# A change to a kernel

A Trainium2 kernel in raw Bass. Each change is traced through the code before it is run; then its result is given, and at the end why.

## The inputs

From the reference program:

~~~python
D_MODEL = 1024
BATCH = 1
SEQ = 256
DEPTH = 2
CHUNK = 64
Q_BLOCK = 128
SSD_HEADS = 16
SSD_HEAD_DIM = 64
SSD_INNER = SSD_HEADS * SSD_HEAD_DIM
SSD_GROUPS = 2
SSD_STATE = 128
SSD_CONV = 4
SSD_CONV_DIM = SSD_INNER + 2 * SSD_GROUPS * SSD_STATE
SB_HEADS = 8
SB_HEAD_DIM = 64
SB_WIDTH = SB_HEADS * SB_HEAD_DIM
MLA_HEADS = 8
MLA_Q_RANK = 256
MLA_KV_RANK = 128
MLA_NOPE = 64
MLA_ROPE = 32
MLA_V = 64
ROPE_THETA = 10000.0
FOX_HEADS = 8
FOX_HEAD_DIM = 64
FOX_WIDTH = FOX_HEADS * FOX_HEAD_DIM
EVEN_IN = SSD_INNER + SSD_CONV_DIM + SSD_HEADS + 3 * SB_WIDTH
EVEN_OUT = SSD_INNER + SB_WIDTH
ODD_IN = MLA_Q_RANK + MLA_KV_RANK + MLA_ROPE + 3 * FOX_WIDTH + FOX_HEADS
ODD_OUT = MLA_HEADS * MLA_V + FOX_WIDTH
MOE_GROUPS = 4
MOE_EXPERTS_PER_GROUP = 4
MOE_EXPERTS = MOE_GROUPS * MOE_EXPERTS_PER_GROUP
MOE_TOP_K = 2
MOE_FF = 256
DEEPNORM_ALPHA = (2.0 * DEPTH) ** 0.25
DEEPNORM_BETA = (8.0 * DEPTH) ** -0.25
LN_EPS = 1e-5
RMS_EPS = 1e-6
N_EVEN = (DEPTH + 1) // 2
def setup_inputs(seed=0):
    out = dict(first_inputs(seed))
    for name, value in second_inputs(seed + 1).items():
        if name != "x":
            out[name + "_2"] = value
    return out
def setup_inputs(seed=0):
    import zlib
    import numpy as np
    out = dict(_drawn_inputs(seed))
    spreads = {}
    factors = {'ev_d_skip': 6.202,
     'ev_norm_g': 2.96,
     'od_q_norm_g': 8.0,
     'od_kv_norm_g': 8.0,
     'moe_b_group': 8.0,
     'moe_b_expert': 4.306,
     'l1_da_q_norm_2': 3.183,
     'l1_da_k_norm_2': 3.714,
     'l1_da_lambda_q1_2': 2.964,
     'l1_da_lambda_q2_2': 3.185,
     'l1_da_subln_2': 3.279,
     'l1_moe_norm_2': 3.969}
    for name, (base, spread) in spreads.items():
        noise = np.random.default_rng([zlib.crc32(name.encode()), seed]).standard_normal(out[name].shape)
        drawn = base * np.exp(spread * noise) if base else spread * noise
        out[name] = __import__('jax').numpy.asarray(drawn.astype(out[name].dtype))
    for name, factor in factors.items():
        out[name] = (out[name] * factor).astype(out[name].dtype)
    return out
~~~

## The kernel

This version passes the check below. Parts that the changes do not touch are left out, as marked.

~~~python
import math
import numpy as np
import concourse.bass as bass
from concourse import mybir
F32 = mybir.dt.float32
F32R = mybir.dt.float32r
I32 = mybir.dt.int32
ALU = mybir.AluOpType
ACT = mybir.ActivationFunctionType
AX = mybir.AxisListType.X
P = 128
D = 1024
S = 256
T = S // P
DC = D // P
# ... lines 16 to 28 left out
SG_W = 2 * D
# ... lines 30 to 33 left out
BLK = 256
MOE_E, MOE_GRP = 16, 4
MOE2_E, MOE2_FF = 8, 3584
DENSE_FF = 2816
# ... lines 38 to 49 left out
def build(nc, w, out):
    sems = {}
    def sem(name):
        if name not in sems:
            sems[name] = nc.alloc_semaphore(name)
        return sems[name]
    def sb(name, shape, dt=F32):
        return nc.alloc_sbuf_tensor(name, shape, dt).ap()
    h = sb("h", [P, T, D])
# ... lines 59 to 61 left out
    ffw_d = sb("ffw_d", [P, 2, BLK // P, D])
    pieces = sb("pieces", [P, PSLOTS, PW])
    norm_vec = sb("norm_vec", [P, 2 * D])
# ... lines 65 to 78 left out
    psum = [nc.alloc_psum_tensor(f"bank{i}", [P, 512], F32).ap() for i in range(8)]
# ... lines 80 to 130 left out
    def rows(mat, k):
        return piece(mat[512 * k:512 * (k + 1), :].rearrange("(p c) n -> p c n", c=4), [P, 4, D])
# ... lines 133 to 168 left out
    for k, t in enumerate(("ev", "m0", "od", "m1", "sg", "ff", "da", "m2")):
        PHASE[t] = k
    FIRST_U = {"mla": 0, "fox": MLA_H, "dat": MLA_H + FOX_H}
    ROUTER = {"m0": 0, "m1": 1, "m2": 2}
# ... lines 173 to 188 left out
    def vlink(ins, *also):
# ... lines 190 to 192 left out
        for s in also:
            nc.vector.sem_inc(s, 1)
    V = nc.vector
    arena_used = []
    def minus_abs(dst, x):
        return V.scalar_tensor_tensor(out=dst, in0=x, scalar=-1.0, in1=x, op0=ALU.mult, op1=ALU.min)
# ... lines 199 to 242 left out
    def rsqrt_vector(x, dst, n):
        roots["asked"] += 1
        V.sem_inc(sem("root_asked"), 1)
# ... lines 246 to 251 left out
    def layer_norm():
# ... lines 253 to 258 left out
        for j in range(T):
            vlink(V.tensor_scalar(h[:, j, :], h[:, j, :], moments[:, j, 0:1], rstd[:, j:j + 1], ALU.subtract, ALU.mult))
            vlink(V.tensor_tensor(h[:, j, :], h[:, j, :], norm_vec[:, 0:D], ALU.mult))
            vlink(V.tensor_tensor(h[:, j, :], h[:, j, :], norm_vec[:, D:2 * D], ALU.add))
# ... lines 263 to 276 left out
    def to_features_vector(t, gain=None):
        for b in range(DC // 2):
# ... lines 279 to 282 left out
            else:
                ins = V.tensor_tensor(xT[:, 2 * b:2 * b + 2, :], src, over(gain[:, 2 * b:2 * b + 2], 2, S), ALU.mult)
            vlink(ins, *([sem("xt_ready")] if b == DC // 2 - 1 else []))
    def project_tensor(pe, t, plan):
        pe.wait_ge(sem("xt_ready"), PHASE[t] + 1)
        for n, (_, kind, g, cols) in enumerate(plan):
# ... lines 289 to 293 left out
            for half in range(2):
# ... lines 295 to 299 left out
                else:
                    for m in range(2):
                        m0 = (2 * half + m) * P
                        for c in range(DC):
                            last = nc.tensor.matmul(bank[:, m * S:(m + 1) * S], wt[:, c, m0:m0 + P], xT[:, c, :],
# ... lines 305 to 332 left out
    def out_vector(t, mixT, n_pieces, scale, gain=None):
        for g in range(2 * n_pieces):
# ... lines 335 to 338 left out
            if gain is not None and k < gain.shape[1]:
                ins = V.tensor_tensor(dst, src, over(gain[:, k, c0:c0 + 2], 2, S), ALU.mult)
# ... lines 341 to 344 left out
        for j in range(T):
            for half in range(2):
                hv = h[:, j, half * 512:(half + 1) * 512]
                vlink(V.scalar_tensor_tensor(out=hv, in0=hv, scalar=scale, in1=psum[2 * j + half],
                                             op0=ALU.mult, op1=ALU.add))
    TRI = [(0, 0), (1, 0), (1, 1)]
    def attention_tensor(pe, t, units, logits, probs, probsT, value, dv):
        U0 = FIRST_U[t]
        for u in range(units + 2):
            if u < units:
# ... lines 355 to 357 left out
            if 1 <= u <= units:
# ... lines 359 to 374 left out
    def attention_scalar(act, t, units, scale, masked, nbias, probs, sums, probsT):
        U0 = FIRST_U[t]
        for u in range(units + 1):
            if u < units:
# ... lines 379 to 385 left out
            if u >= 1:
# ... lines 387 to 390 left out
                nc.scalar.copy(probsT[:, v % 2, :, :], psum[2 + v % 2][:, 0:3 * P].rearrange("p (i t) -> p i t", i=3))\
                    .then_inc(sem("at_probst"), 1)
    def attention_vector(t, units, scale, mask_of, masked, nbias, sums, write):
        U0 = FIRST_U[t]
        for u in range(units + 1):
            if u < units:
# ... lines 397 to 411 left out
    def setup_gpsimd(pool):
# ... lines 413 to 422 left out
        def select(m, op, fill, cm, step, base=0):
            return g.affine_select(out=m, in_=m, compare_op=op, fill=fill, base=base, pattern=[[step, P]],
# ... lines 425 to 427 left out
        select(above, ALU.is_gt, 0.0, 1, -1)
        select(atleast, ALU.is_ge, 0.0, 1, -1)
        for i in (0, 2):
            select(mask_causal[:, i, :], ALU.is_ge, NEG, 1, -1)
            select(mask_strict[:, i, :], ALU.is_gt, NEG, -1, 1)
# ... lines 433 to 441 stand in the diff
            if a is not None:
# ... lines 443 to 448 stand in the diff
    xp = xp_flat.rearrange("p (c t) -> p c t", c=CONV_C)
    xc = ca(CONV_C, S)
    sbq, sbk, sbv = ca(4, S), ca(4, S), ca(T, SB_W)
    xs_tok, xdt = ca(T, SSD_INNER), ca(T, SSD_INNER)
    ev_mix = ca(T, SSD_INNER + SB_W)
# ... lines 454 to 467 left out
    def even_tensor(pe):
# ... lines 469 to 498 left out
        for s in range(9):
            if s < 8:
                j, q = divmod(s, 4)
# ... lines 502 to 508 left out
            if s >= 1:
                j, q = divmod(s - 1, 4)
# ... lines 511 to 552 left out
    def even_scalar(act):
        A = nc.scalar
        n = 0
        for n, (name, _, _, _) in enumerate(even_pieces):
            full_wait(act, "ev", 0, n)
            b0 = psum[2 * (n % 3)]
            if name == "z":
                A.activation(zs[:, 0, n * 512:(n + 1) * 512], b0, ACT.Silu).then_inc(sem("bank0_read"), 1)
            elif name == "xbc":
                c = 4 * (n - 2)
                A.copy(xp[:, c:c + 2, 3:], b0.rearrange("p (c t) -> p c t", c=2)).then_inc(sem("bank0_read"), 1)
            elif name == "dt":
                A.copy(dt_raw[:, 0, :], b0[:, 0:SSD_H]).then_inc(sem("bank0_read"), 1)
            elif name == "q":
                A.mul(sbq[:, 0:2, :], b0.rearrange("p (c t) -> p c t", c=2), HD ** -0.5)\
                    .then_inc(sem("bank0_read"), 1)
            elif name == "k":
                A.copy(sbk[:, 0:2, :], b0.rearrange("p (c t) -> p c t", c=2)).then_inc(sem("bank0_read"), 1)
            else:
                A.copy(sbv[:, 0, :], b0).then_inc(sem("bank0_read"), 1)
# ... lines 573 to 586 left out
        A.copy(state[:, 0:512], psum[0])
        A.copy(state[:, 512:1024], psum[1]).then_inc(sem("ev_state"), 1)
# ... lines 589 to 611 left out
    def even_vector(dve):
# ... lines 613 to 646 left out
        vlink(V.scalar_tensor_tensor(out=dt, in0=dt_raw, scalar=0.0, in1=dt_e, op0=ALU.max, op1=ALU.add))
        dve.wait_ge(sem("ev_a_exp"), 1)
        vlink(V.scalar_tensor_tensor(out=da, in0=dt, scalar=-1.0, in1=over(a_neg, 1, T), op0=ALU.mult, op1=ALU.mult),
              sem("ev_da_ready"))
        for n in range(5):
            dve.wait_ge(sem("ev_tok_turned"), n + 1)
            if n < 4:
                k, j = divmod(n, 2)
# ... lines 655 to 668 left out
        for s in range(9):
            if s < 8:
                j, q = divmod(s, 4)
# ... lines 672 to 675 left out
            if s >= 1:
                j, q = divmod(s - 1, 4)
# ... lines 678 to 700 left out
        for s in range(SB_H + 2):
            if s >= 2:
# ... lines 703 to 709 left out
                vlink(V.tensor_tensor(sb_w[:, v % 2], sb_w[:, v % 2], cv, ALU.subtract))
# ... lines 711 to 729 left out
        dve.sem_inc(sem("phase_done"), 1)
# ... lines 731 to 736 left out
    def plain(size):
        at = carved[0]
        carved[0] += size
        assert carved[0] <= ARENA
        return arena[:, at:at + size]
    GU_PIECES, DOWN_PIECES = DC // 2, BLK // P
    gu_hi, gu_lo = parts("gu_hi", DC, 2 * BLK), parts("gu_lo", DC, 2 * BLK)
# ... lines 744 to 750 stand in the diff
    junk_row = arena[:, carved[0]:carved[0] + D]
    hidT_hi, hidT_lo = parts("hidt_hi", 2, 2, P), parts("hidt_lo", 2, 2, P)
    pick_t = parts("pick_t", T, P)
    pick_r = parts("pick_r", T, P)
    normed = arena[:, carved[0]:carved[0] + T * D].rearrange("p (j d) -> p j d", j=T)
    yg_hi, yg_lo = parts("yg_hi", D), parts("yg_lo", D)
    xg_hi, xg_lo = parts_at("xg_hi", xt_at, DC, P), parts_at("xg_lo", xt_at + 4 * DC * P, DC, P)
    ov_x = pieces[:, 0, 0:DC * P].rearrange("p (c t) -> p c t", c=DC)
    ov_y = pieces[:, 0, DC * P:DC * P + D]
# ... lines 760 to 764 left out
    row_gate = tiny(4)
    SLOTS = P
    FFS = {"m0": (0, 0, 0, MOE_GRP, 4), "m1": (16, 16, 4, MOE_GRP, 4), "ff": (32, 32, 8, 1, DENSE_FF // BLK),
           "m2": (43, 54, 8, MOE2_E, MOE2_FF // BLK)}
    FF_PHASE = {"m0": 0, "m1": 1, "ff": 2, "m2": 3}
# ... lines 770 to 776 stand in the diff
            pe.sem_inc(sem(name), CREDIT)
        pe.sem_inc(sem("gu_piece"), GU_USED)
        pe.sem_inc(sem("down_piece"), DOWN_USED)
    def make_step(t, u, i, c):
        b0, s0, _, _, nb = FFS[t]
        if t == "ff":
            blk = b0 + c // 2
            return {"s": s0 + 4 * i + c, "G": blk + 2 * i, "slot": blk % 2, "uses": blk // 2 + i + 1, "par": c % 2,
                    "col": None, "tile": c % 2, "first": isinstance(i, int) and i == 0 and c < 2}
        return {"s": s0 + nb * u + 2 * i + c, "G": b0 + nb * u + 2 * i + c, "slot": (b0 + c) % 2,
                "uses": (b0 + c) // 2 + nb // 2 * u + i + 1, "par": c % 2, "col": (2 * i + c if nb == 4 else 0), "tile": 0,
                "first": isinstance(i, int) and i == 0 and c == 0, "q": FFS[t][2] + u}
    def middle(eng, t, u, fn, peel=False):
        nb = FFS[t][4]
        period, n = (4, 2 * nb) if t == "ff" else (2, nb)
        loops = (n - 2) // period
        def run(i):
            for c in range(1, period + 1):
                fn(make_step(t, u, i, c), make_step(t, u, i, c - 1), make_step(t, u, i, c + 1))
        if loops == 1:
            run(0)
        else:
            if peel:
                run(0)
            with eng.Fori(1 if peel else 0, loops) as i:
                run(i)
        last = make_step(t, u, loops, 1)
        fn(last, make_step(t, u, loops, 0), None)
        return last
    def units(eng, t, unit):
        n = FFS[t][3]
        with eng.Fori(0, n - 1) as u:
            unit(u, False)
        unit(n - 1, True)
    def three_products(bank, a, b, start, stop):
        (a_hi, a_lo), (b_hi, b_lo) = a, b
        nc.tensor.matmul(bank, a_lo, b_hi, start=start, stop=False)
        nc.tensor.matmul(bank, a_hi, b_lo, start=False, stop=False)
        return nc.tensor.matmul(bank, a_hi, b_hi, start=False, stop=stop)
    def gate_up_tensor(pe, st, x, pair):
        if pair == 0:
            pe.wait_ge(sem("hid_done"), st["s"] - 1 + CREDIT)
        for k in (2 * pair, 2 * pair + 1):
            pe.wait_ge(sem("gu_split"), GU_PIECES * st["G"] + k + 1 + GU_CREDIT)
# ... lines 821 to 823 left out
    def turn_tensor(pe, st):
        pe.wait_ge(sem("hid_done"), st["s"] + 1 + CREDIT)
        for f in range(2):
            at = st["par"] * BLK + f * P
            last = nc.tensor.transpose(psum[2][:, at:at + P], hid[:, st["par"], f * P:(f + 1) * P], ident)
        last.then_inc(sem("hid_turned"), 1)
# ... lines 830 to 836 stand in the diff
                                      (hidT_hi[:, st["par"], f, :], hidT_lo[:, st["par"], f, :]),
                                      (dn_hi[:, f, cols], dn_lo[:, f, cols]), st["first"] and f == 0, final and f == 1)
            last.then_inc(sem("down_piece"), 1)
    def gather_matmuls():
        for c in range(DC):
# ... lines 842 to 847 left out
    def gather_tensor(pe, q):
        pe.wait_ge(sem("pick_ready"), q + 1)
        if not (isinstance(q, int) and q == 0):
            pe.wait_ge(sem("scatter_read"), 4 * (q - 1) + CREDIT)
# ... lines 852 to 860 left out
    def scatter_tensor(pe, q):
        pe.wait_ge(sem("yg_split"), q + 1)
        for k in range(4):
            j, half = divmod(k, 2)
            for part, src in enumerate((yg_lo, yg_hi)):
                last = nc.tensor.matmul(psum[SCATTER_BANKS[k]], pick_r[:, j, :], src[:, half * 512:(half + 1) * 512],
                                        start=(part == 0), stop=(part == 1))
            last.then_inc(sem("scattered"), 1)
    def ff_begin_tensor(pe, t, phase, route):
        pe.wait_ge(sem("phase_done"), phase)
        src = h
        if t in ("ff", "m2"):
            pe.wait_ge(sem("normed"), PHASE[t] - 3)
            src = tok if t == "m2" else normed
# ... lines 875 to 891 left out
    def dense_tensor(pe):
        ff_begin_tensor(pe, "ff", 5, None)
# ... lines 894 to 897 left out
        def step(st, prev, following):
            gate_up_tensor(pe, st, x_of(st), 0)
            turn_tensor(pe, prev)
            gate_up_tensor(pe, st, x_of(st), 1)
            down_tensor(pe, prev, following is None)
        first = make_step("ff", 0, 0, 0)
        gate_up_tensor(pe, first, x_of(first), 0)
        gate_up_tensor(pe, first, x_of(first), 1)
        last = middle(pe, "ff", 0, step, True)
        turn_tensor(pe, last)
        down_tensor(pe, last, True)
    def moe_tensor(pe, t, phase, route):
        ff_begin_tensor(pe, t, phase, route)
        q0 = FFS[t][2]
        def x(c):
            return xg_hi[:, c, :], xg_lo[:, c, :]
        def first_step(u, q):
            pe.wait_ge(sem("rows_split"), 2 * q + 2)
            st = make_step(t, u, 0, 0)
            gate_up_tensor(pe, st, x, 0)
            gate_up_tensor(pe, st, x, 1)
        def step(st, prev, following):
            gate_up_tensor(pe, st, x, 0)
            turn_tensor(pe, prev)
            gate_up_tensor(pe, st, x, 1)
            if prev["first"]:
                pe.wait_ge(sem("scatter_read"), 4 * prev["q"] + CREDIT)
            down_tensor(pe, prev)
        def unit(u, final):
            q = q0 + u
            last = middle(pe, t, u, step, True)
            turn_tensor(pe, last)
            if not final:
                gather_tensor(pe, q + 1)
                pe.wait_ge(sem("pickr_ready"), q + 1)
                permute_tensor(pe, sem("permuted"))
            down_tensor(pe, last, True)
            if not final:
                first_step(u + 1, q + 1)
            scatter_tensor(pe, q)
        pe.wait_ge(sem("tok_ready"), ROUTER[t] + 1)
        gather_tensor(pe, q0)
        pe.wait_ge(sem("first_gates"), ROUTER[t] + 1)
        permute_tensor(pe, sem("permuted"))
        first_step(0, q0)
        units(pe, t, unit)
        overflow_tensor(pe, t)
    def gu_hi_scalar(act, blk, ks):
        for k in ks:
            if k == 0:
                act.wait_ge(sem(f"gu_landed{blk['slot']}"), 32 * blk["uses"])
            act.wait_ge(sem("gu_piece"), GU_PIECES * (blk["s"] - 1) + k + 1 + GU_USED)
            nc.scalar.copy(gu_hi[:, 2 * k:2 * k + 2, :], ffw_gu[:, blk["slot"], 2 * k:2 * k + 2, :])\
                .then_inc(sem("gu_hi_ready"), 1)
    def down_hi_scalar(act, blk, f):
        if f == 0:
            act.wait_ge(sem(f"down_landed{blk['slot']}"), 16 * blk["uses"])
        act.wait_ge(sem("down_piece"), DOWN_PIECES * (blk["s"] - 1) + f + 1 + DOWN_USED)
        nc.scalar.copy(dn_hi[:, f, :], ffw_d[:, blk["slot"], f, :]).then_inc(sem("down_hi_ready"), 1)
    def silu_scalar(act, st):
        act.wait_ge(sem("gu_piece"), GU_PIECES * (st["s"] + 1) + GU_USED)
        act.wait_ge(sem("hid_done"), st["s"] - 1 + CREDIT)
        nc.scalar.activation(silu_buf[:, st["par"], :], psum[st["par"]][:, 0:BLK], ACT.Silu).then_inc(sem("silu_done"), 1)
    def hidt_hi_scalar(act, st):
        act.wait_ge(sem("hid_turned"), st["s"] + 1)
        act.wait_ge(sem("down_piece"), DOWN_PIECES * (st["s"] - 1) + DOWN_USED)
        nc.scalar.copy(hidT_hi[:, st["par"]].rearrange("p f t -> p (f t)"),
                       psum[2][:, st["par"] * BLK:(st["par"] + 1) * BLK]).then_inc(sem("hidt_hi_ready"), 1)
    def rows_hi_scalar(act, q):
        for k in range(2):
            act.wait_ge(sem("gathered"), 2 * q + k + 1)
            nc.scalar.copy(xg_hi[:, 4 * k:4 * k + 4, :].rearrange("p c t -> p (c t)"), psum[5 + k])\
                .then_inc(sem("rows_hi_ready"), 1)
    def sums_hi_scalar(act, q, last):
        act.wait_ge(sem("scattered"), 4 * q + CREDIT)
# ... lines 973 to 979 stand in the diff
            act.wait_ge(sem("normed"), PHASE[t] - 3)
        if t == "ff":
            act.wait_ge(sem("xt_ready"), PHASE[t] + 1)
            for j in range(T):
                nc.scalar.copy(xt_hi[:, 4 * j:4 * j + 4, :], xT[:, 4 * j:4 * j + 4, :]).then_inc(sem("xt_hi_ready"), 1)
        elif t != "m2":
            for j in range(T):
                ins = nc.scalar.copy(tok[:, j, :], h[:, j, :])
            ins.then_inc(sem("tok_ready"), 1)
            act.wait_ge(sem("xt_turned"), DC // 2 * (PHASE[t] + 1))
# ... lines 990 to 999 stand in the diff
            def step(st, prev, following):
                if st["tile"]:
                    if following is not None:
                        gu_hi_scalar(act, following, (0, 1))
                    hidt_hi_scalar(act, prev)
                    if following is not None:
                        gu_hi_scalar(act, following, (2,))
                    silu_scalar(act, st)
                    if following is not None:
                        gu_hi_scalar(act, following, (3,))
                else:
                    hidt_hi_scalar(act, prev)
                    silu_scalar(act, st)
                    down_hi_scalar(act, st, 0)
                    down_hi_scalar(act, st, 1)
            first = make_step(t, 0, 0, 0)
            gu_hi_scalar(act, first, (0, 1, 2, 3))
            silu_scalar(act, first)
            down_hi_scalar(act, first, 0)
            down_hi_scalar(act, first, 1)
            hidt_hi_scalar(act, middle(act, t, 0, step))
            return
# ... lines 1022 to 1028 stand in the diff
                if nxt is not None:
                    gu_hi_scalar(act, nxt, (0, 1))
                hidt_hi_scalar(act, prev)
                if nxt is not None:
                    gu_hi_scalar(act, nxt, (2,))
                silu_scalar(act, st)
                if nxt is not None:
                    gu_hi_scalar(act, nxt, (3,))
                down_hi_scalar(act, st, 0)
                down_hi_scalar(act, st, 1)
            last = middle(act, t, u, step)
            hidt_hi_scalar(act, last)
            if not final:
# ... lines 1042 to 1054 stand in the diff
        for k in ks:
# ... lines 1056 to 1064 stand in the diff
        dve.wait_ge(sem("silu_done"), st["s"] + 1)
        up = psum[st["par"]][:, BLK:2 * BLK]
        if st["col"] is None:
            ins = V.tensor_tensor(hid[:, st["par"], :], silu_buf[:, st["par"], :], up, ALU.mult)
        else:
            ins = V.scalar_tensor_tensor(out=hid[:, st["par"], :], in0=silu_buf[:, st["par"], :],
                                         scalar=row_gate[:, st["col"]:st["col"] + 1], in1=up, op0=ALU.mult, op1=ALU.mult)
        ins.then_inc(sem("hid_done"), 1)
    def hidt_lo_vector(dve, st):
        dve.wait_ge(sem("hidt_hi_ready"), st["s"] + 1)
        rest(hidT_lo[:, st["par"]].rearrange("p f t -> p (f t)"), psum[2][:, st["par"] * BLK:(st["par"] + 1) * BLK],
             hidT_hi[:, st["par"]].rearrange("p f t -> p (f t)")).then_inc(sem("hidt_split"), 1)
    def pick_vector(dve, t, u, q):
        if not (isinstance(q, int) and q == 0):
            dve.wait_ge(sem("pick_ready"), q)
        V.tensor_copy(unit_row, row_of[:, :, bass.ds(u, 1)].rearrange("p j a -> p (j a)")).then_inc(sem("unit_picked"), 1)
        if isinstance(u, int) and u == 0:
            V.sem_inc(sem("unit_picked"), 1)
        else:
            cols = gates[:, :, bass.ds(4 * u, 4)] if t != "m2" else gates[:, :, bass.ds(u, 4)]
# ... lines 1085 to 1089 left out
    def rows_lo_vector(dve, q):
        for k in range(2):
            dve.wait_ge(sem("rows_hi_ready"), 2 * q + k + 1)
            rest(xg_lo[:, 4 * k:4 * k + 4, :].rearrange("p c t -> p (c t)"), psum[5 + k],
                 xg_hi[:, 4 * k:4 * k + 4, :].rearrange("p c t -> p (c t)")).then_inc(sem("rows_split"), 1)
    def row_gate_vector(dve, q, s):
# ... lines 1096 to 1116 stand in the diff
            def step(st, prev, following):
                if st["tile"]:
                    if following is not None:
                        gu_lo_vector(dve, following, (0, 1))
                    hidt_lo_vector(dve, prev)
                    if following is not None:
                        gu_lo_vector(dve, following, (2,))
                    hidden_vector(dve, st)
                    if following is not None:
                        gu_lo_vector(dve, following, (3,))
# ... lines 1127 to 1139 stand in the diff
                hv = h[:, k // 2, (k % 2) * 512:(k % 2 + 1) * 512]
                vlink(V.tensor_tensor(hv, psum[3 + k], hv, ALU.add))
            return
        def begin(st, following, q):
# ... lines 1144 to 1155 stand in the diff
                pick_vector(dve, t, u + 1, q + 1)
            def step(st, prev, following):
                nxt = following if following is not None else (None if final else make_step(t, u + 1, 0, 0))
                if nxt is not None:
                    gu_lo_vector(dve, nxt, (0, 1))
                hidt_lo_vector(dve, prev)
                if nxt is not None:
                    gu_lo_vector(dve, nxt, (2,))
# ... lines 1164 to 1171 stand in the diff
                rows_lo_vector(dve, q + 1)
                row_gate_vector(dve, q + 1, s0 + nb * (u + 1))
# ... lines 1174 to 1186 stand in the diff
        if b is None:
            return m
        return m[:, :, bass.ds(b * BLK, BLK)] if axis else m[:, bass.ds(b * BLK, BLK), :]
    def load_gate_up(sp, wg, wu, e, b, slot, landed):
        for k, m in enumerate((wg, wu)):
            sp.dma_start(ffw_gu[:, slot, :, k * BLK:(k + 1) * BLK],
                         block_part(m, e, b, 1).rearrange("a (p c) n -> p (a c) n", c=DC)).then_inc(landed, 16)
    def load_down(sp, wd, e, b, slot, landed):
        sp.dma_start(ffw_d[:, slot], block_part(wd, e, b, 0).rearrange("a (f p) n -> p (a f) n", p=P))\
            .then_inc(landed, 16)
    def ff_sync(sp, t, wg, wu, wd):
        b0, _, q0, n_units, nb = FFS[t]
        if t == "m2":
            def place(u, i, c):
                return u, 2 * i + c, nb * u + 2 * i + c
        elif t == "ff":
# ... lines 1203 to 1207 left out
        def gate_up(u, i, c):
            e, b, n = place(u, i, c)
            slot = (b0 + c) % 2
            sp.wait_ge(sem("gu_split"), GU_PIECES * (b0 + n - 1) + GU_CREDIT)
            load_gate_up(sp, wg, wu, e, b, slot, sem(f"gu_landed{slot}"))
# ... lines 1213 to 1219 stand in the diff
                for c in range(2):
                    gate_up(u, i, c + 1)
                    down(u, i, c)
        def last_pair(u, i, following):
            gate_up(u, i, 1)
            down(u, i, 0)
            if following:
# ... lines 1227 to 1229 left out
        if t == "ff":
            pairs(0, 0, nb // 2)
            down(0, nb // 2, 0)
            return
        if t == "m2":
            with sp.Fori(0, n_units - 1) as u:
                pairs(u, 0, nb // 2 - 1)
                last_pair(u, nb // 2 - 1, True)
            pairs(n_units - 1, 0, nb // 2 - 1)
            last_pair(n_units - 1, nb // 2 - 1, False)
        else:
            pairs(0, 0, n_units * nb // 2 - 1)
            last_pair(0, n_units * nb // 2 - 1, False)
        overflow_sync(sp, t, wg, wu, wd)
    OV_UNIT = {"pe": 3, "dve": 12, "act": 0}
    OV_BLOCK = {"pe": 3, "dve": 4, "act": 1}
    def ov_at(eng, t, u, b, k):
        nb = FFS[t][4]
        return (OV_UNIT[eng] + nb * OV_BLOCK[eng]) * u + OV_BLOCK[eng] * b + k
# ... lines 1249 to 1251 left out
    def ov_blocks(eng, t, fn):
        nb = FFS[t][4]
        if nb == 4:
            for b in range(nb):
                fn(b)
        else:
            with eng.Fori(0, nb) as b:
                fn(b)
    def overflow_sync(sp, t, wg, wu, wd):
        flag = ov_begin(sp, t)
# ... lines 1262 to 1268 stand in the diff
                    e, col = (4 * u + b, None) if nb == 4 else (u, b)
                    load_gate_up(sp, wg, wu, e, col, 0, sem(f"ov_load_{t}"))
                    load_down(sp, wd, e, col, 0, sem(f"ov_load_{t}"))
                ov_blocks(sp, t, load)
            sp.wait_ge(sem(f"ov_pe_{t}"), ov_at("pe", t, n_units, 0, 0))
    def overflow_tensor(pe, t):
        flag = ov_begin(pe, t)
        n_units, nb = FFS[t][3], FFS[t][4]
        done, dve, act = sem(f"ov_pe_{t}"), sem(f"ov_dve_{t}"), sem(f"ov_act_{t}")
        with pe.If(flag > 0):
            with pe.Fori(0, n_units) as u:
# ... lines 1280 to 1284 left out
                def block_of(b):
                    pe.wait_ge(dve, ov_at("dve", t, u, b, 8))
                    pe.wait_ge(sem(f"ov_load_{t}"), 48 * (nb * u + b + 1))
# ... lines 1288 to 1295 left out
                    for half in range(2):
                        for f in range(2):
                            last = nc.tensor.matmul(psum[3 + half], ov_hidT[:, f, :],
                                                    ffw_d[:, 0, f, half * 512:(half + 1) * 512], start=(f == 0), stop=(f == 1))
                    last.then_inc(done, 1)
                ov_blocks(pe, t, block_of)
                pe.wait_ge(dve, ov_at("dve", t, u, nb, 8))
                for k in range(4):
                    last = nc.tensor.matmul(psum[(3, 4, 5, 6)[k]], pick_r[:, k // 2, :].bitcast(F32),
                                            ov_y[:, (k % 2) * 512:(k % 2 + 1) * 512], start=True, stop=True)
                last.then_inc(done, 1)
    def overflow_scalar(act, t):
        flag = ov_begin(act, t)
        with act.If(flag > 0):
            with act.Fori(0, FFS[t][3]) as u:
# ... lines 1311 to 1314 left out
    def overflow_vector(dve, t):
        flag = ov_begin(dve, t)
        n_units, nb = FFS[t][3], FFS[t][4]
        done, pe = sem(f"ov_dve_{t}"), sem(f"ov_pe_{t}")
        with dve.If(flag > 0):
            with dve.Fori(0, n_units) as u:
                def step(ins, b, k):
                    ins.then_inc(done, 1)
                    dve.wait_ge(done, ov_at("dve", t, u, b, k))
                rows = row_of[:, :, bass.ds(u, 1)].rearrange("p j a -> p (j a)")
                step(V.tensor_copy(unit_row, rows), 0, 1)
                step(V.tensor_scalar(unit_row, unit_row, -float(SLOTS), None, ALU.add), 0, 2)
                cols = gates[:, :, bass.ds(4 * u, 4)] if nb == 4 else gates[:, :, bass.ds(u, 4)]
                step(V.tensor_copy(unit_gate, cols), 0, 3)
                V.memset(ov_y, 0.0)
                V.tensor_scalar(pick_t[:, 0, :], row_index, unit_row[:, 0:1], None, ALU.is_equal)
                step(V.tensor_scalar(pick_t[:, 1, :], row_index, unit_row[:, 1:2], None, ALU.is_equal), 0, 4)
                dve.wait_ge(pe, ov_at("pe", t, u, 0, 2))
                for k in range(2):
                    src = psum[5 + k].rearrange("p (c t) -> p c t", c=4)
                    step(V.tensor_copy(ov_x[:, 4 * k:4 * k + 4, :], src), 0, 5 + k)
                step(V.tensor_copy(pick_r.rearrange("p j t -> p (j t)"), psum[7][:, 0:2 * P]), 0, 7)
                V.tensor_copy(row_gate, psum[7][:, 256:260]).then_inc(done, 1)
                def block_of(b):
                    dve.wait_ge(sem(f"ov_act_{t}"), ov_at("act", t, u, b, 1))
                    step(V.tensor_tensor(hid[:, 0, :], silu_buf[:, 0, :], psum[0][:, BLK:2 * BLK], ALU.mult), b, 9)
                    dve.wait_ge(pe, ov_at("pe", t, u, b, 4))
                    step(V.tensor_copy(ov_hidT.rearrange("p f t -> p (f t)"), psum[2][:, 0:BLK]), b, 10)
                    dve.wait_ge(pe, ov_at("pe", t, u, b, 5))
                    col = b if nb == 4 else 0
                    for half in range(2):
                        cols = slice(half * 512, (half + 1) * 512)
                        step(V.scalar_tensor_tensor(out=ov_y[:, cols], in0=psum[3 + half], scalar=row_gate[:, col:col + 1],
                                                    in1=ov_y[:, cols], op0=ALU.mult, op1=ALU.add), b, 11 + half)
                ov_blocks(dve, t, block_of)
                dve.wait_ge(pe, ov_at("pe", t, u, nb, 3))
                for k in range(4):
                    hv = h[:, k // 2, (k % 2) * 512:(k % 2 + 1) * 512]
                    step(V.tensor_tensor(hv, psum[(3, 4, 5, 6)[k]], hv, ALU.add), nb, 9 + k)
    FFR = {"m0": True, "m1": True, "m2": False}
# ... lines 1355 to 1364 left out
        vlink(V.tensor_reduce(out=value, in_=vals, axis=AX, op=ALU.max))
        vlink(V.tensor_tensor(r_eq[:, :, 0:n], vals, value.to_broadcast([P, T, n]), ALU.is_equal))
        vlink(V.tensor_tensor(r_sc[:, :, 0:n], r_eq[:, :, 0:n], over(rank[:, 0:n], 1, T), ALU.mult))
        vlink(V.tensor_reduce(out=r_m2, in_=r_sc[:, :, 0:n], axis=AX, op=ALU.max))
        vlink(V.tensor_tensor(onehot, r_sc[:, :, 0:n], r_m2.to_broadcast([P, T, n]), ALU.is_equal))
    def route_vector(dve, t, bias):
# ... lines 1371 to 1375 left out
        if grouped:
# ... lines 1377 to 1380 left out
            vlink(V.tensor_tensor(r_e[:, :, 0:4], logit[:, :, 0:4], r_m.to_broadcast([P, T, 4]), ALU.subtract))
# ... lines 1382 to 1396 left out
        def exponents():
            vlink(V.tensor_tensor(r_e[:, :, 4:4 + n], vals, r_m.to_broadcast([P, T, n]), ALU.subtract))
# ... lines 1399 to 1408 left out
        vlink(V.scalar_tensor_tensor(out=row_of, in0=rows, scalar=1.0, in1=member, op0=ALU.add, op1=ALU.mult))
        vlink(V.tensor_scalar(row_of, row_of, -1.0, None, ALU.add))
        pick_vector(dve, t, 0, FFS[t][2])
        vlink(V.tensor_reduce(out=r_sum[:, 0], in_=psum[7][:, 16:24], axis=AX, op=ALU.max))
# ... lines 1413 to 1416 left out
        rows_lo_vector(dve, FFS[t][2])
# ... lines 1418 to 1422 left out
        vlink(V.tensor_reduce(out=r_sum, in_=r_two[:, :, 0:n], axis=AX, op=ALU.add))
# ... lines 1424 to 1436 left out
    def moe_first_vector(dve, t, i):
# ... lines 1438 to 1443 left out
        dve.sem_inc(sem("phase_done"), 1)
    def normed_vector(t, gain=None):
        dst = tok if t == "m2" else normed
        rms_scale(h, junk_row, D, rstd)
# ... lines 1448 to 1462 left out
    odd_mix = ca(T, D)
# ... lines 1464 to 1542 left out
    def odd_scalar(act):
        A = nc.scalar
        for n, (name, _, _, cols) in enumerate(odd_pieces):
            full_wait(act, "od", 0, n)
            b0 = psum[2 * (n % 3)]
            b0c = b0.rearrange("p (c t) -> p c t", c=2)
            if name == "q":
                ins = A.mul(fox_q[:, 0:2, :], b0c, HD ** -0.5)
            elif name == "k":
                ins = A.copy(fox_k[:, 0:2, :], b0c)
            else:
                ins = A.copy({"c": c_tok, "v": fox_v, "f": f_x}[name][:, 0, :], b0[:, 0:cols])
# ... lines 1555 to 1559 left out
        for j in range(T):
            qv = q_cat[:, j].rearrange("p h d -> p (h d)")
            A.copy(qv[:, 0:512], psum[2 * j])
            ins = A.copy(qv[:, 512:], psum[2 * j + 1][:, 0:MLA_H * MLA_K - 512])
# ... lines 1564 to 1571 left out
    def rope(x1, x2, cos, sin, tmps):
# ... lines 1573 to 1577 left out
        vlink(V.tensor_tensor(x1, a, b, ALU.subtract))
        vlink(V.tensor_tensor(x2, c, d, ALU.add))
    def odd_vector(dve):
# ... lines 1581 to 1633 left out
        vlink(V.scalar_tensor_tensor(out=log_f, in0=f_x, scalar=0.0, in1=f_e, op0=ALU.max, op1=ALU.add))
# ... lines 1635 to 1657 left out
        dve.sem_inc(sem("phase_done"), 1)
    ca = carver()
    ca(3 * D)
# ... lines 1661 to 1698 left out
    def sg_vector(dve):
# ... lines 1700 to 1720 left out
        dve.sem_inc(sem("phase_done"), 1)
    def dense_vector(dve):
        normed_vector("ff")
        to_features_vector("ff", par["l0_ffn_norm_2"])
        for j in range(T):
            dve.wait_ge(sem("xt_hi_ready"), j + 1)
            vlink(rest(xt_lo[:, 4 * j:4 * j + 4, :], xT[:, 4 * j:4 * j + 4, :], xt_hi[:, 4 * j:4 * j + 4, :]),
                  *([sem("xt_split")] if j else []))
        ff_vector(dve, "ff")
        dve.sem_inc(sem("phase_done"), 1)
    def moe_second_vector(dve):
        dve.wait_ge(sem("norm_landed"), 176)
        normed_vector("m2", norm_vec[:, 0:D])
        dve.sem_inc(sem("tok_ready"), 1)
        to_features_vector("m2")
        route_vector(dve, "m2", None)
        ff_vector(dve, "m2")
        dve.sem_inc(sem("phase_done"), 1)
    ca = carver()
    ca(3 * D)
    MAPS = 2 * DA_H
    da_qk = ca(T, 2 * MAPS, HD)
    da_v = ca(T, D)
    da_qkT = ca(2 * DA_H, S)
    da_mix = ca(T, D)
# ... lines 1746 to 1783 left out
    def da_scalar(act):
        A = nc.scalar
        rsqrt_scalar(act, sq, T)
        for n in range(6):
# ... lines 1788 to 1790 left out
            A.copy(dst, psum[2 * (n % 3)]).then_inc(sem("bank0_read"), 1)
# ... lines 1792 to 1799 left out
    def da_vector(dve):
# ... lines 1801 to 1830 left out
        vlink(V.tensor_tensor(neg_lam, lam_sum[:, 1:2], lam_sum[:, 0:1], ALU.subtract))
# ... lines 1832 to 1858 left out
        for j in range(T):
            y = da_mix[:, j, :].rearrange("p (h d) -> p h d", d=P)
            sqv = da_qk[:, 0].rearrange("p m d -> p (m d)")[:, 0:D].rearrange("p (h d) -> p h d", d=P)
# ... lines 1862 to 1871 left out
        dve.sem_inc(sem("phase_done"), 1)
    block = nc.Block()
    with block as block:
        @block.sync
        def _(sp):
            sp.dma_start(h, w["x"][0].rearrange("(j p) d -> p j d", p=P)).then_inc(sem("x_landed"), 16)
            def load_pieces(a, b):
                for n in range(a, b):
                    if n >= PSLOTS:
                        name, count = released[n - PSLOTS]
                        sp.wait_ge(sem(name), count)
                    sp.dma_start(piece_ap(n), piece_list[n][0]).then_inc(sem(f"piece_landed{n % PSLOTS}"), 16)
            load_pieces(0, EVEN_END)
            ff_sync(sp, "m0", w["moe_w_gate"][0], w["moe_w_up"][0], w["moe_w_down"][0])
            load_pieces(EVEN_END, ODD_END)
            ff_sync(sp, "m1", w["moe_w_gate"][1], w["moe_w_up"][1], w["moe_w_down"][1])
            load_pieces(ODD_END, SG_END)
            ff_sync(sp, "ff", w["l0_ffn_w_gate_2"], w["l0_ffn_w_up_2"], w["l0_ffn_w_down_2"])
            load_pieces(SG_END, DA_END)
            ff_sync(sp, "m2", w["l1_moe_w_gate_2"], w["l1_moe_w_up_2"], w["l1_moe_w_down_2"])
            sp.wait_ge(sem("phase_done"), 8)
            sp.dma_start(out[0].rearrange("(j p) d -> p j d", p=P), h).then_inc(sem("out_written"), 16)
            sp.wait_ge(sem("out_written"), 16)
# ... lines 1895 to 1899 left out
        def _(pe):
            credits_tensor(pe)
            even_tensor(pe)
            moe_tensor(pe, "m0", 1, par["route_w0"])
            odd_tensor(pe)
            moe_tensor(pe, "m1", 3, par["route_w1"])
# ... lines 1906 to 1908 left out
            moe_tensor(pe, "m2", 7, par["route_w2"])
        @block.scalar
        def _(act):
            even_scalar(act)
            ff_scalar(act, "m0")
            odd_scalar(act)
            ff_scalar(act, "m1")
            sg_scalar(act)
            ff_scalar(act, "ff")
            da_scalar(act)
            ff_scalar(act, "m2")
        @block.vector
        def _(dve):
            for i in range(8):
                vlink(V.memset(rank[:, i:i + 1], float(8 - i)))
# ... lines 1924 to 1930 stand in the diff
            moe_first_vector(dve, "m1", 1)
            sg_vector(dve)
            dense_vector(dve)
            da_vector(dve)
            moe_second_vector(dve)
INPUTS = [
# ... lines 1937 to 1939 left out
    "moe_w_up", "moe_w_down", "positions_2", "l0_mix_norm_2", "l0_sg_w_in_2", "l0_sg_v_norm_2",
# ... lines 1941 to 1943 left out
    "l1_da_subln_2", "l1_da_w_out_2", "l1_moe_norm_2", "l1_moe_w_router_2", "l1_moe_w_gate_2",
    "l1_moe_w_up_2", "l1_moe_w_down_2",
]
def kernel(**inputs):
# ... lines 1948 to 1960 left out
    out = nc.dram_tensor("out", (1, S, D), _mybir.dt.float32, kind="ExternalOutput").ap()
# ... lines 1962 to 1964 left out
~~~

## The check

Each version is built for the chip and then run in the instruction-level simulator with its race detector on. The run must end, and the outputs must be finite and agree with the reference within bounds. A version can fail by a data race, a semaphore race, a deadlock, NaN or inf, wrong values, a read of memory that it has not written, or a refusal by the build. The simulator fills memory that was never written with NaN and refuses most reads of bytes that still belong to an earlier tile. The race detector takes semaphore waits and drains, with what follows from them, as order. Queue order serves between TensorE's matmuls and transposes, except in the row-tile case below; on another engine it does not order a compute instruction's write after an earlier compute instruction's read, whatever the distance. It also counts as data races, when nothing orders them, two engines on one PSUM bank and 32-partition quadrant, reads included; two matmuls from different row tiles of one tiling mode into one bank and quadrant; and two Pool instructions in which different Q7 cores both read or both write the same 16 partitions, the cores being counted from each operand's start partition. A wait on an engine's compute instruction covers its earlier compute instructions. Most reads of SBUF or PSUM bytes last written under another tensor's name are refused, padding included.

## Change 1, to the kernel above

~~~diff
--- before.py
+++ after.py
@@ -433,9 +433,12 @@
             last = select(keep_strict[:, i, :], ALU.is_gt, 0.0, -1, 1)
         last.then_inc(sem("const_ready"), 1)
     def phases_gpsimd(pool):
+        pool.sem_inc(sem("down_split1"), DOWN_CREDIT)
+        pool.sem_inc(sem("h_added"), ADDED_CREDIT)
         plan = [(0, w["ln1_g"][0], w["ln1_b"][0]), (1, w["ln2_g"][0], w["ln2_b"][0]),
                 (2, w["ln1_g"][1], w["ln1_b"][1]), (3, w["ln2_g"][1], w["ln2_b"][1]),
-                (4, w["l0_sg_v_norm_2"][0:D], w["l0_sg_v_norm_2"][D:2 * D]), (5, w["l1_moe_norm_2"], None)]
+                (4, w["l0_sg_v_norm_2"][0:D], w["l0_sg_v_norm_2"][D:2 * D]), (5, w["l1_moe_norm_2"], None), (7, None, None)]
+        work = {1: "m0", 3: "m1", 5: "ff", 7: "m2"}
         for phase, a, b in plan:
             if phase:
                 pool.wait_ge(sem("phase_done"), phase)
@@ -443,6 +446,8 @@
                 pool.dma_start(norm_vec[:, 0:D], bcast(a)).then_inc(sem("norm_landed"), 16)
             if b is not None:
                 pool.dma_start(norm_vec[:, D:2 * D], bcast(b)).then_inc(sem("norm_landed"), 16)
+            if phase in work:
+                ff_gpsimd(pool, work[phase])
     ca = carver()
     zs = ca(T, SSD_INNER)
     xp_flat = ca(CONV_C * (S + CONV_K - 1))
@@ -744,7 +749,7 @@
     dn_hi, dn_lo = parts("dn_hi", DOWN_PIECES, D), parts("dn_lo", DOWN_PIECES, D)
     tok_at = arena_at + 4 * carved[0]
     tok = plain(T * D).rearrange("p (j d) -> p j d", j=T)
-    plain(T * D)
+    stage = plain(T * D).rearrange("p (k n) -> p k n", k=4)
     xt_hi, xt_lo = parts_at("xt_hi", tok_at, DC, S), parts_at("xt_lo", tok_at + 4 * DC * S, DC, S)
     silu_buf = plain(2 * BLK).rearrange("p (a b) -> p a b", a=2)
     hid = plain(2 * BLK).rearrange("p (a b) -> p a b", a=2)
@@ -770,7 +775,8 @@
     SCATTER_BANKS = (5, 6, 3, 4)
     CREDIT = 2
     GU_CREDIT = 2 * GU_PIECES
-    DOWN_CREDIT = 2 * DOWN_PIECES
+    DOWN_CREDIT = 2
+    ADDED_CREDIT = 4
     GU_USED, DOWN_USED = GU_PIECES, 2 * DOWN_PIECES
     def credits_tensor(pe):
         for name in ("hid_done", "scattered", "scatter_read"):
@@ -830,7 +836,7 @@
     def down_tensor(pe, st, final=False):
         pe.wait_ge(sem("hidt_split"), st["s"] + 1)
         for f in range(DOWN_PIECES):
-            pe.wait_ge(sem("down_split"), DOWN_PIECES * st["G"] + f + 1 + DOWN_CREDIT)
+            pe.wait_ge(sem(f"down_split{f}"), st["G"] + 1 + DOWN_CREDIT)
             for half in range(2):
                 cols = slice(half * 512, (half + 1) * 512)
                 last = three_products(psum[3 + 2 * st["tile"] + half],
@@ -973,7 +979,17 @@
         act.wait_ge(sem("down_piece"), DOWN_PIECES * (last["s"] + 1) + DOWN_USED)
         for half in range(2):
             nc.scalar.copy(yg_hi[:, half * 512:(half + 1) * 512], psum[3 + half]).then_inc(sem("yg_hi_ready"), 1)
+    def stage_scalar(act, q):
+        for k in range(4):
+            act.wait_ge(sem("scattered"), 4 * q + k + 1 + CREDIT)
+            act.wait_ge(sem("h_added"), 4 * (q - 1) + k + 1 + ADDED_CREDIT)
+            nc.scalar.copy(stage[:, k, :], psum[SCATTER_BANKS[k]]).then_inc(sem("scatter_read"), 1)
+    def pickr_scalar(act, q):
+        act.wait_ge(sem("permuted"), q + 1)
+        act.wait_ge(sem("scattered"), 4 * q + CREDIT)
+        nc.scalar.copy(pick_r.rearrange("p j t -> p (j t)"), psum[7][:, 0:2 * P]).then_inc(sem("pickr_ready"), 1)
     def ff_scalar(act, t):
+        q0 = FFS[t][2]
         act.wait_ge(sem("phase_done"), PHASE[t])
         if t in ("ff", "m2"):
             rsqrt_scalar(act, sq, T)
@@ -990,10 +1006,13 @@
             for j in range(T):
                 ins = nc.scalar.activation(h[:, j, :], h[:, j, :], ACT.Copy, scale=ALPHA)
             ins.then_inc(sem("h_scaled"), 1)
-        def begin(st, following):
+        def begin(st, following, q):
             gu_hi_scalar(act, following, (0, 1, 2))
             silu_scalar(act, st)
             gu_hi_scalar(act, following, (3,))
+            if not (isinstance(q, int) and q == q0):
+                stage_scalar(act, q - 1)
+            pickr_scalar(act, q)
             down_hi_scalar(act, st, 0)
             down_hi_scalar(act, st, 1)
         if t == "ff":
@@ -1022,7 +1041,6 @@
         gu_hi_scalar(act, make_step(t, 0, 0, 0), (0, 1, 2, 3))
         act.wait_ge(sem("route_masked"), ROUTER[t] + 1)
         nc.scalar.activation(r_e, r_e, ACT.Exp).then_inc(sem("route_exp"), 1)
-        q0, nb = FFS[t][2], FFS[t][4]
         def unit(u, final):
             def step(st, prev, following):
                 nxt = following if following is not None else (None if final else make_step(t, u + 1, 0, 0))
@@ -1042,13 +1060,40 @@
                 rows_hi_scalar(act, q0 + u + 1)
             sums_hi_scalar(act, q0 + u, last)
             if not final:
-                begin(make_step(t, u + 1, 0, 0), make_step(t, u + 1, 0, 1))
+                begin(make_step(t, u + 1, 0, 0), make_step(t, u + 1, 0, 1), q0 + u + 1)
+            else:
+                stage_scalar(act, q0 + u)
         rows_hi_scalar(act, q0)
-        begin(make_step(t, 0, 0, 0), make_step(t, 0, 0, 1))
+        begin(make_step(t, 0, 0, 0), make_step(t, 0, 0, 1), q0)
         units(act, t, unit)
         overflow_scalar(act, t)
         if t in ("m0", "m1"):
             rsqrt_scalar(act, sq, T)
+    def ff_gpsimd(pool, t):
+        g = nc.gpsimd
+        q0 = FFS[t][2]
+        def down_lo(blk):
+            pool.wait_ge(sem("down_hi_ready"), DOWN_PIECES * (blk["G"] + 1))
+            g.tensor_tensor(dn_lo[:, 1, :], ffw_d[:, blk["slot"], 1, :], dn_hi[:, 1, :].bitcast(F32), ALU.subtract)\
+                .then_inc(sem("down_split1"), 1)
+        def add(q):
+            for k in range(4):
+                pool.wait_ge(sem("scatter_read"), 4 * q + k + 1 + CREDIT)
+                hv = h[:, k // 2, (k % 2) * 512:(k % 2 + 1) * 512]
+                g.tensor_tensor(hv, stage[:, k, :], hv, ALU.add).then_inc(sem("h_added"), 1)
+        def step(st, prev, following):
+            if not st["tile"]:
+                down_lo(st)
+        def unit(u, final):
+            middle(pool, t, u, step)
+            add(q0 + u)
+            if not final:
+                down_lo(make_step(t, u + 1, 0, 0))
+        down_lo(make_step(t, 0, 0, 0))
+        if t == "ff":
+            middle(pool, t, 0, step)
+        else:
+            units(pool, t, unit)
     def rest(out, x, hi):
         return V.tensor_tensor(out, x, hi.bitcast(F32), ALU.subtract)
     def gu_lo_vector(dve, blk, ks):
@@ -1056,9 +1101,9 @@
             dve.wait_ge(sem("gu_hi_ready"), GU_PIECES * blk["G"] + k + 1)
             rest(gu_lo[:, 2 * k:2 * k + 2, :], ffw_gu[:, blk["slot"], 2 * k:2 * k + 2, :], gu_hi[:, 2 * k:2 * k + 2, :])\
                 .then_inc(sem("gu_split"), 1)
-    def down_lo_vector(dve, blk, f):
-        dve.wait_ge(sem("down_hi_ready"), DOWN_PIECES * blk["G"] + f + 1)
-        rest(dn_lo[:, f, :], ffw_d[:, blk["slot"], f, :], dn_hi[:, f, :]).then_inc(sem("down_split"), 1)
+    def down_lo_vector(dve, blk):
+        dve.wait_ge(sem("down_hi_ready"), DOWN_PIECES * blk["G"] + 1)
+        rest(dn_lo[:, 0, :], ffw_d[:, blk["slot"], 0, :], dn_hi[:, 0, :]).then_inc(sem("down_split0"), 1)
     def first_weights_vector(dve, t, ks):
         gu_lo_vector(dve, make_step(t, 0, 0, 0), ks)
     def hidden_vector(dve, st):
@@ -1096,21 +1141,12 @@
         dve.wait_ge(sem("permuted"), q + 1)
         dve.wait_ge(sem("hid_done"), s + CREDIT)
         V.tensor_copy(row_gate, psum[7][:, 256:260]).then_inc(sem("rowgate_ready"), 1)
-    def pickr_vector(dve, q):
-        dve.wait_ge(sem("scattered"), 4 * q + CREDIT)
-        V.tensor_copy(pick_r.rearrange("p j t -> p (j t)"), psum[7][:, 0:2 * P]).then_inc(sem("pickr_ready"), 1)
     def sums_lo_vector(dve, q):
         for half in range(2):
             dve.wait_ge(sem("yg_hi_ready"), 2 * q + half + 1)
             cols = slice(half * 512, (half + 1) * 512)
             last = rest(yg_lo[:, cols], psum[3 + half], yg_hi[:, cols])
         last.then_inc(sem("yg_split"), 1)
-    def scatter_vector(dve, q):
-        for k in range(4):
-            j, half = divmod(k, 2)
-            dve.wait_ge(sem("scattered"), 4 * q + k + 1 + CREDIT)
-            hv = h[:, j, half * 512:(half + 1) * 512]
-            V.tensor_tensor(hv, psum[SCATTER_BANKS[k]], hv, ALU.add).then_inc(sem("scatter_read"), 1)
     def ff_vector(dve, t):
         b0, s0, q0, n_units, nb = FFS[t]
         if t == "ff":
@@ -1127,13 +1163,11 @@
                 else:
                     hidt_lo_vector(dve, prev)
                     hidden_vector(dve, st)
-                    down_lo_vector(dve, st, 0)
-                    down_lo_vector(dve, st, 1)
+                    down_lo_vector(dve, st)
             first = make_step(t, 0, 0, 0)
             gu_lo_vector(dve, first, (0, 1, 2, 3))
             hidden_vector(dve, first)
-            down_lo_vector(dve, first, 0)
-            down_lo_vector(dve, first, 1)
+            down_lo_vector(dve, first)
             hidt_lo_vector(dve, middle(dve, t, 0, step))
             dve.wait_ge(sem("down_piece"), DOWN_PIECES * (s0 + 2 * nb) + DOWN_USED)
             for k in range(4):
@@ -1144,12 +1178,8 @@
             gu_lo_vector(dve, following, (0, 1, 2))
             dve.wait_ge(sem("rowgate_ready"), q + 1)
             hidden_vector(dve, st)
-            if not (isinstance(q, int) and q == q0):
-                scatter_vector(dve, q - 1)
-                pickr_vector(dve, q)
             gu_lo_vector(dve, following, (3,))
-            down_lo_vector(dve, st, 0)
-            down_lo_vector(dve, st, 1)
+            down_lo_vector(dve, st)
         def unit(u, final):
             q = q0 + u
             if not final:
@@ -1164,8 +1194,7 @@
                 hidden_vector(dve, st)
                 if nxt is not None:
                     gu_lo_vector(dve, nxt, (3,))
-                down_lo_vector(dve, st, 0)
-                down_lo_vector(dve, st, 1)
+                down_lo_vector(dve, st)
             last = middle(dve, t, u, step)
             hidt_lo_vector(dve, last)
             if not final:
@@ -1174,13 +1203,10 @@
             sums_lo_vector(dve, q)
             if not final:
                 begin(make_step(t, u + 1, 0, 0), make_step(t, u + 1, 0, 1), q + 1)
-            else:
-                scatter_vector(dve, q)
         row_gate_vector(dve, q0, s0)
-        pickr_vector(dve, q0)
         begin(make_step(t, 0, 0, 0), make_step(t, 0, 0, 1), q0)
         units(dve, t, unit)
-        dve.wait_ge(sem("scatter_read"), 4 * (q0 + n_units) + CREDIT)
+        dve.wait_ge(sem("h_added"), 4 * (q0 + n_units) + ADDED_CREDIT)
         overflow_vector(dve, t)
     def block_part(m, e, b, axis):
         m = m.unsqueeze(0) if e is None else m[bass.ds(e, 1)]
@@ -1213,7 +1239,8 @@
         def down(u, i, c):
             e, b, n = place(u, i, c)
             slot = (b0 + c) % 2
-            sp.wait_ge(sem("down_split"), DOWN_PIECES * (b0 + n - 1) + DOWN_CREDIT)
+            for f in range(DOWN_PIECES):
+                sp.wait_ge(sem(f"down_split{f}"), b0 + n - 1 + DOWN_CREDIT)
             load_down(sp, wd, e, b, slot, sem(f"down_landed{slot}"))
         def pairs(u, lo, hi):
             with sp.Fori(lo, hi) as i:
@@ -1262,7 +1289,8 @@
         b0, s0, q0, n_units, nb = FFS[t]
         with sp.If(flag > 0):
             sp.wait_ge(sem("gu_split"), GU_PIECES * (b0 + nb * n_units) + GU_CREDIT)
-            sp.wait_ge(sem("down_split"), DOWN_PIECES * (b0 + nb * n_units) + DOWN_CREDIT)
+            for f in range(DOWN_PIECES):
+                sp.wait_ge(sem(f"down_split{f}"), b0 + nb * n_units + DOWN_CREDIT)
             with sp.Fori(0, n_units) as u:
                 def load(b):
                     sp.wait_ge(sem(f"ov_dve_{t}"), ov_at("dve", t, u, b, 8))
@@ -1924,7 +1952,7 @@
             dve.wait_ge(sem("const_ready"), 1)
             dve.wait_ge(sem("index_ready"), 1)
             dve.sem_inc(sem("gu_split"), GU_CREDIT)
-            dve.sem_inc(sem("down_split"), DOWN_CREDIT)
+            dve.sem_inc(sem("down_split0"), DOWN_CREDIT)
             even_vector(dve)
             moe_first_vector(dve, "m0", 0)
             odd_vector(dve)
~~~

### Trace

1. The diff, hunk by hunk.
- `phases_gpsimd`: credits `down_split1` +2 and `h_added` +4; new plan entry `(7, None, None)`; `ff_gpsimd` called at phases 1, 3, 5, 7.
- The unnamed `plain(T * D)` becomes `stage`, F32 [P, 4, 512], in `arena`.
- `DOWN_CREDIT` 4 → 2; `ADDED_CREDIT` = 4.
- `down_tensor` waits on `down_split{f}` ≥ G+3.
- New ScalarE `stage_scalar` (banks 5, 6, 3, 4 → `stage`, incs `scatter_read`) and `pickr_scalar` (bank 7 → `pick_r`).
- ScalarE `begin` takes q and calls both; the final unit calls `stage_scalar`.
- New `ff_gpsimd`: `dn_lo[:, 1]` and `h += stage` on Pool.
- `down_lo_vector` keeps f = 0; `pickr_vector` and `scatter_vector` go; the last VectorE wait moves to `h_added`.
- SP waits on both `down_split` semaphores; VectorE credits `down_split0` +2.

2. `down_split0/1` counts. Each starts at 2 and gains 1 per block. PE waits G+1+2: G = 0 needs 3, which is credit plus block 0. Does Pool visit every block? In m0, `down_lo(make_step(t,0,0,0))` gives G = 0. `middle` with nb = 4, period 2, loops 1 gives c = 1, 2, and `last` gives 2·1+1 = 3. After `add`, G = 4 follows. The last unit ends at G = 15 with 18 counted, and m1 opens at G = 16 needing 19. In ff only even c pass `not st["tile"]`: G = 32, then c = 2, 4 give 33+2i and 34+2i for i = 0..4, ending at 42; m2 starts at 43. Pool waits `down_hi_ready` ≥ 2(G+1), both ScalarE copies. SP's old wait 2(n−1)+4 meant n−1 blocks split; the new n−1+2 means the same on each semaphore. The counts agree.

3. Is `dn_lo[:, 1]` overwritten while PE reads it? `down_hi_scalar` f = 1 waits `down_piece` ≥ 2(s−1)+2+4, the end of step s−1's f = 1 products, and Pool waits on that copy. ScalarE's next write of `dn_hi[:, 1]` waits on PE's step s, which waited `down_split1`. Closed in both directions.

4. `stage` bytes. `normed` starts at a later `carved[0]`; `xt_lo` ends at `tok_at` + 4·2·DC·S bytes = 4096 words, so it spans `tok` and also the 2048 words of `stage`, under the name `xt_lo`. That is phase ff, which uses no `stage`. In m2 ScalarE writes each `stage[:, k]` before Pool reads it, by `scatter_read` ≥ 4q+k+3, so the read finds the `arena` name. The overwrite is ordered by `h_added` ≥ 4(q−1)+k+5: q = 0 needs k+1 ≤ 4 (credit); q = 1 needs k+5, Pool's add (0, k).

5. Pool on `h`. The first add needs ScalarE's stage copy, whose wait covers ScalarE's earlier `h_scaled` activation. Add (q+1, k) follows add (q, k) through `h_added`, the stage copy and `scatter_read`. VectorE resumes at `h_added` ≥ 4(q0+n)+4: m0 gives 20 = 4+16.

6. Legality. Pool touches only SBUF. The definition of `parts` is left out; `.bitcast(F32)` on `dn_hi` and `pick_r` points to a float32r type. The Trainium skill does not say whether GpSimd may write float32r, so a build refusal can be neither shown nor excluded.

7. Pool against Pool. All operands start at partition 0 over 128 partitions, so each 16-partition group stays with one core. No conflict by the detector's core rule.

8. Deadlock? Unit u on PE: `gather_tensor(q+1)` waits `scatter_read` ≥ 4q+2, stage q−1, issued in ScalarE's `begin(q)` earlier. `pickr_ready` ≥ q+1 comes from the same `begin`. In `begin(q)`, `stage_scalar(q−1)` needs `scattered`, which PE issues after `first_step`; `first_step` needs only gate/up pieces split earlier. It also needs `h_added` for q−2: Pool's `add(q−2)` sits after `middle` of unit q−2, whose `down_hi_ready` came long before. Pool's `add(q)` waits for `begin(q+1)`'s stage, and `down_lo` of the next first block follows, matching ScalarE's order of stage then `down_hi`. PE's next step issues gate/up pair 0 (pieces 0, 1), pair 1 (pieces 2, 3, whose hi copies precede the stage), then waits `scatter_read` ≥ 4q+2 and `down_split`. No cycle appears.

9. Banks 3–6. The stage copy of each bank waits for its own `scattered` count. PE reuses 3, 4 after `scatter_read` ≥ 4·prev["q"]+2 and 5, 6 after the gather wait. VectorE's `rows_lo` and `sums_lo` reads precede the scatter through `rows_split` and `yg_split`; the next `rows_lo` follows the gather. After the final stage, `overflow_tensor` waits on VectorE, which has passed `h_added`. These banks are ordered.

10. Bank 7. Before the change both readers, `V.tensor_copy(row_gate, psum[7][:, 256:260])` and the `pick_r` copy of `psum[7][:, 0:2 * P]`, ran on VectorE. Now the second runs on ScalarE over all 128 partitions. The Trainium skill, "PSUM — Partial Sum Buffer", states that a ScalarE read and a VectorE read of one bank and quadrant collide even at disjoint columns, and the check counts it. Is `pickr_scalar(q)` ordered against `row_gate_vector(q)`?
- The waits of `pickr_scalar` are `permuted` ≥ q+1 and `scattered` ≥ 4q+2, both from PE. `row_gate_vector` waits on the same `permuted`.
- For q > q0: VectorE runs `row_gate_vector(q)`, then `sums_lo_vector(q−1)`, which incs `yg_split`. PE's scatter (q−1) waits `yg_split` ≥ q, and ScalarE waits on `scattered`. A wait on `sums_lo` covers the earlier `row_gate` copy. Ordered.
- For q = q0 = 0: `scattered` ≥ 2 is met by credit and no stage runs, so another chain is needed.

11. The first unit, traced. VectorE order: `first_weights_vector` and `rows_lo_vector(q0)` within routing, then in `ff_vector` `row_gate_vector(dve, q0, s0)`, then `begin` with `gu_lo_vector(following, (0, 1, 2))`. ScalarE `begin(st0, st1, 0)`:
- `gu_hi` k = 0, 1, 2 of s = 1 wait `gu_piece` ≥ k+1+4, PE's `first_step` pieces of G = 0.
- `silu_scalar` waits `gu_piece` ≥ 8 and `hid_done` ≥ 0−1+2 = 1, met by credit.
- `gu_hi` k = 3 waits `gu_piece` ≥ 8.
- `pickr_scalar` reads bank 7.
PE's `first_step` waited `rows_split` ≥ 2 and `gu_split` up to 4+8 = 12, block 0's pieces. `ff_vector` splits no piece of block 0, so those increments all come from VectorE instructions ahead of `row_gate_vector`. No ScalarE wait reaches `rowgate_ready` or any later VectorE instruction. In reverse, `row_gate_vector` waits only `permuted` ≥ 1 and `hid_done` ≥ 2 (credit), neither following the `pick_r` copy. The two reads of bank 7 are unordered. The same holds at q0 = 4 and q0 = 8, where `scattered` ≥ 4q0+2 was met in the previous phase and `hid_done` ≥ s0+1 as well.

12. The overwrite of bank 7 by the next permute is covered against the `pick_r` copy by `pickr_ready` ≥ q+1, and `pick_r` is rewritten only after `scattered` ≥ 4q+2. Both hold.

13. Weighing. Counts, slots and liveness close. A refusal of Pool's write to `dn_lo` is possible but unsupported by the printed lines. The missing order between ScalarE's `pick_r` copy and VectorE's `row_gate` copy on bank 7 exists on every schedule and is met in the first unit of m0. The forecast is a PSUM bank conflict reported as a data race.

Verdict before the run: it fails with a data race (chance of passing: 12 in 100).

### Result

The version failed with a data race.

~~~text
PsumBankConflict: PSUM bank conflict (core 0): Activation READ(bank7) and the earlier DVE READ(bank7) both use PSUM bank 7, partitions 0-31, and nothing orders them: the earlier instruction is DVE instruction #251 and engine Activation is only synchronized with DVE instructions through #250.
Prior Instruction I-8609 : DVE TensorCopy wait:S[hid_done]>=2 out=[dt.float32@small_set+442:[[896, 128], [1, 4]]] in=[dt.float32@bank7_set+256:[[512, 128], [1, 4]]]  update:S[rowgate_ready]++1
Current Instruction I-6086 : ACT TensorCopy wait:S[scattered]>=2 out=[dt.float32r@pick_r_58_set:[[256, 128], [1, 256]]] in=[dt.float32@bank7_set:[[512, 128], [1, 256]]]  update:S[pickr_ready]++1
~~~

## Trying a fix

Steps 10 and 11 found it: ACT's I-6086 reads bank 7 into `pick_r`, unordered with I-8609, DVE #251, the `row_gate` copy; ACT is synchronized only through #250. `pickr_scalar` must wait for `rowgate_ready` at q+1, which serves every q.

~~~diff
--- before.py
+++ after.py
@@ -987,4 +987,5 @@
     def pickr_scalar(act, q):
         act.wait_ge(sem("permuted"), q + 1)
+        act.wait_ge(sem("rowgate_ready"), q + 1)
         act.wait_ge(sem("scattered"), 4 * q + CREDIT)
         nc.scalar.copy(pick_r.rearrange("p j t -> p (j t)"), psum[7][:, 0:2 * P]).then_inc(sem("pickr_ready"), 1)
~~~

`rowgate_ready` gains one per unit, so q+1 names this unit's copy; `hidden_vector` already relies on that count. The copy waits only for `permuted` and earlier `hid_done`, neither of which needs this `pick_r` copy, so no cycle arises. `pickr_ready` now also carries the `row_gate` read to PE's next permute. The remaining risk is a second fault among the Pool additions or left-out lines, hidden by this early stop. Chance of passing: 87 in 100.

The patched version passed the check.

The run confirms that waiting on `rowgate_ready` removes the conflict; the patched version was not run on a chip. It cures the fault: both copies keep their engines, and the change stays whole. It gives up only the overlap of the two bank 7 reads. For q > q0 that order already existed through `yg_split` and `scattered`, and the kept wait on `permuted` is now implied.

## Why change 1 failed

The check's rule decides: two engines on one PSUM bank and quadrant need an order, reads included. The Trainium skill, "PSUM — Partial Sum Buffer", agrees, whatever the columns. Before the change both copies ran on VectorE, so these two reads were not of two engines. By that page, on a chip an overlap of the two reads raises `PSUM_COLLISION` and can return wrong data (not run).

The trace in hindsight. The forecast was right, by the right cause; steps 10 and 11 decided it. Two statements off that path are false. In step 4, `xt_lo` starts at `tok_at + 4 * DC * S`, so it covers the words of `stage` alone; it is `xt_hi` that covers `tok`. In step 8, `first_step` does not need only gate/up pieces, since it also waits `rows_split` ≥ 2q+2 and, in `gate_up_tensor`, `hid_done`. Neither bears on the verdict.

Step 11 inferred that block 0's `gu_split` increments precede `row_gate_vector`, although the call of `first_weights_vector` is left out; the message's order through the instruction just before the copy agrees with it. Step 9 rests in part on lines left out of `ov_begin` and `overflow_tensor`. Step 6's doubt is settled for the build: the patched version, which keeps Pool's `dn_lo` write, was built and passed, and the message shows `pick_r` as float32r. That write on a chip is not run.

To carry over. When one of two accesses to one PSUM bank and quadrant, reads included, moves to another engine, find a chain of waits or drains between the two accesses themselves, since a shared wait on the producer does not order one against the other. Test that chain also at the first trip of each loop, where credits or earlier counts can satisfy the waits that give order on later trips.
